# A change to a kernel

A Trainium2 kernel in Tile for eight cores. Each change is traced through the code before it is run; then its result is given, and at the end why.

## The inputs

From the reference program:

~~~python
D_MODEL = 1024
BATCH = 1
SEQ = 256
DEPTH = 1
DEC_BATCH = 1
DEC_SEQ = 2048
PAST_LEN = 128
D_MIX = D_MODEL
HEAD_DIM = 64
N_Q_HEADS = (D_MIX // 2) // HEAD_DIM
N_KV_HEADS = 2
Q_PER_KV = N_Q_HEADS // N_KV_HEADS
D_ATTN = N_Q_HEADS * HEAD_DIM
D_KV = N_KV_HEADS * HEAD_DIM
D_LRU = D_MIX - D_ATTN
N_LRU_BLOCKS = 8
LRU_BLOCK = D_LRU // N_LRU_BLOCKS
LRU_C = 8.0
CONV_W = 4
CONV_PAD = (2, 1)
D_IN = D_ATTN + 2 * D_KV + 2 * D_LRU
D_FF = 4 * D_MODEL
GRID_W = 64
ROPE_HALF = HEAD_DIM // 2
ROPE_THETA = 10000.0
Q_BLOCK = 128
EPS = 1e-6
kernel_name = "hymba_rglru_axial_gqa_encoder"
_drawn_inputs = setup_float32
def setup_float32(seed: int = 0) -> dict:
    key = jax.random.key(0)
    ks = jax.random.split(key, 20)
    f32 = jnp.float32
    def nrm(k, shape, scale):
        return jax.random.normal(k, shape, f32) * scale
    a0 = jax.random.uniform(ks[12], (DEPTH, 2, D_LRU), f32, minval=0.9, maxval=0.999)
    return {
        "x_prompt": nrm(ks[0], (BATCH, SEQ, D_MODEL), 1.0),
        "x_sample": nrm(ks[1], (DEC_BATCH, DEC_SEQ, D_MODEL), 1.0),
        "norm_mix_g": 1.0 + nrm(ks[2], (DEPTH, D_MODEL), 0.02),
        "w_in": nrm(ks[3], (DEPTH, D_MODEL, D_IN), D_MODEL ** -0.5),
        "q_norm_g": 1.0 + nrm(ks[4], (DEPTH, HEAD_DIM), 0.02),
        "k_norm_g": 1.0 + nrm(ks[5], (DEPTH, HEAD_DIM), 0.02),
        "conv_w": nrm(ks[6], (DEPTH, CONV_W, D_LRU), CONV_W ** -0.5),
        "conv_b": nrm(ks[7], (DEPTH, D_LRU), 0.01),
        "lru_wa": nrm(ks[8], (DEPTH, 2, N_LRU_BLOCKS, LRU_BLOCK, LRU_BLOCK), LRU_BLOCK ** -0.5),
        "lru_ba": nrm(ks[9], (DEPTH, 2, D_LRU), 0.01),
        "lru_wx": nrm(ks[10], (DEPTH, 2, N_LRU_BLOCKS, LRU_BLOCK, LRU_BLOCK), LRU_BLOCK ** -0.5),
        "lru_bx": nrm(ks[11], (DEPTH, 2, D_LRU), 0.01),
        "lru_lambda": jnp.log(a0) - jnp.log1p(-a0),
        "w_out": nrm(ks[13], (DEPTH, D_MIX, D_MODEL), D_MIX ** -0.5),
        "norm_mlp_g": 1.0 + nrm(ks[14], (DEPTH, D_MODEL), 0.02),
        "w_up": nrm(ks[15], (DEPTH, D_MODEL, D_FF), D_MODEL ** -0.5),
        "w_down": nrm(ks[16], (DEPTH, D_FF, D_MODEL), D_FF ** -0.5),
        "norm_final_g": 1.0 + nrm(ks[17], (D_MODEL,), 0.02),
    }
def setup_float32(seed=0):
    import zlib
    import numpy as np
    out = dict(_drawn_inputs(seed))
    spreads = {}
    factors = {'norm_mix_g': 4.647,
     'q_norm_g': 8.0,
     'k_norm_g': 8.0,
     'lru_ba': 36.691,
     'lru_bx': 33.948,
     'norm_mlp_g': 10.885,
     'norm_final_g': 8.213,
     'conv_b': 6.241}
    for name, (base, spread) in spreads.items():
        noise = np.random.default_rng([zlib.crc32(name.encode()), seed]).standard_normal(out[name].shape)
        drawn = base * np.exp(spread * noise) if base else spread * noise
        out[name] = __import__('jax').numpy.asarray(drawn.astype(out[name].dtype))
    for name, factor in factors.items():
        out[name] = (out[name] * factor).astype(out[name].dtype)
    return out
def setup_inputs():
    return {k: jnp.asarray(v).astype(jnp.bfloat16) for k, v in setup_float32(0).items()}
~~~

## The kernel

This version passes the check below. Parts that the changes do not touch are left out, as marked.

~~~python
import numpy as np
import ml_dtypes
import concourse.bass as bass
import concourse.tile as tile
from concourse import mybir
BF = mybir.dt.bfloat16
F32 = mybir.dt.float32
ALU = mybir.AluOpType
AF = mybir.ActivationFunctionType
X = mybir.AxisListType.X
ALL8 = ("core_a", "core_b", "hbm")
GROUPS = [list(range(8))]
EPS = 1e-6
# ... lines 14 to 40 left out
def kernel(tc, ins, outs):
# ... lines 42 to 56 left out
    xp_d = ins["x_prompt"][0]
# ... lines 58 to 63 left out
    def sp_t(dt=F32, n=1024):
        return PSP.tile([128, n], dt, name="sp", tag="sp")
    def mm_t(dt=F32, n=512):
        return PMM.tile([128, n], dt, name="mm", tag="mm")
    def acc_t():
        return PMM.tile([128, 512], F32, name="acc", tag="acc")
# ... lines 70 to 83 left out
    R = Region(144 * K, 207 * K)
    TOP = R
    xs = [R("xs%d" % a, [128, 1024], BF) for a in range(2)]
    ident = R("ident", [128, 128], BF)
    cmod = R("cmod", [128, 128], F32)
    misc = R("misc", [128, 384], BF)
    maskb = misc[:, 0:256].rearrange("p (c q) -> p c q", c=2)
    small = R("small", [128, 64], F32)
    st = R("st", [128, 32], F32)
    mhalf = R("mhalf", [128, 32], F32)
    ones = R("ones", [128, 128], BF)
    xq = R("xq", [128, 256], BF)
    catA = [R("catA%d" % a, [128, 4, 128], BF) for a in range(2)]
    catP = R("catP", [128, 4, 32], BF)
    catR = R("catR", [128, 4, 288], BF)
    mpad = R("mpad", [128, 128], BF)
    x1a = R("x1a", [128, 1024], F32)
    x1q = R("x1q", [128, 256], F32)
    h2a = R("h2a", [128, 1024], BF)
    h2q = R("h2q", [128, 256], BF)
    h2TA = R("h2TA", [128, 8, 160], BF)
    h2TB = R("h2TB", [128, 8, 128], BF)
    gml = R("gml", [128, 1024], BF)
    gmq = R("gmq", [128, 256], BF)
# ... lines 108 to 123 stand in the diff
    win_kv = W1("win_kv", [128, 8, 256], BF)
    win_xb = [W1("win_xb%d" % i, [128, 4, 512], BF) for i in range(2)]
    xpr = W1("xpr", [128, 1024], BF)
    rope = W1("rope", [128, 2, 3, 64], F32)
    cosg = W1("cosg", [128, 2, 2, 3, 64], F32)
    gqk = W1("gqk", [128, 2, 64], BF)
    gqf = W1("gqf", [128, 2, 64], F32)
    gmix = W1("gmix", [128, 8], BF)
    gmixf = W1("gmixf", [128, 8], F32)
    hT = [W1("hT%d" % a, [128, 8, n], BF) for a, n in enumerate((128, 128, 32))]
# ... lines 134 to 139 left out
    qtmp = [[W2("qt%d%d" % (i, j), [128, 512], F32) for j in range(4)] for i in range(2)]
    ktmp = [W3("kt%d" % j, [128, 384], F32) for j in range(4)]
    krow = W3("krow", [128, 3, 128], BF)
# ... lines 143 to 146 left out
    xcb = W3("xcb", [128, 2304], BF)
    thr = W3("thr", [128, 2304], F32)
    thi = W3("thi", [128, 2304], F32)
    ev = W3("ev", [128, 2304], F32)
    hbt = W3("hbt", [128, 2304], BF)
    hs = W3("hs", [64, 2304], BF)
    vec = W3("vec", [128, 8], BF)
    vecf = W3("vecf", [128, 8], F32)
    sp_ = W3("sp_", [128, 16], F32)
    wraw = W3("wraw", [128, 2, 64], BF)
    wab = W3("wab", [128, 128], BF)
    wxb = W3("wxb", [128, 128], BF)
    dcw = W3("dcw", [128, 2, 64], BF)
    esum = W3("esum", [128, 2, 64], BF)
    win_r = w_in.rearrange("(k p) n -> p k n", p=128)
    DVE, ACT, POOL, PE = mybir.EngineType.DVE, mybir.EngineType.Activation, mybir.EngineType.Pool, mybir.EngineType.PE
    gate = mybir.DependencyInfo(mybir.DependencyClass.Sync, mybir.DependencyReason.DATA)
    def gated(d, on):
        tc.add_manual_dep(d.ins, on.ins.name, gate, reason="keep the exchanges' DMA rings free")
    ms_ = tc.manual_schedule(engines={DVE, ACT, POOL, PE})
    ms_.__enter__()
    nc.sync.dma_start(out=xs[0][:], in_=xs_d[0:128])
# ... lines 169 to 177 stand in the diff
        nc.gpsimd.dma_start(out=vec[:, j:j + 1], in_=ins[nm][0].flatten().rearrange("(c o) -> c o", o=1))
    nc.gpsimd.dma_start(out=vec[0:64, 3:4], in_=ins["conv_b"][0].rearrange("(c o) -> c o", o=1))
    nc.gpsimd.dma_start(out=vec[:, 4:6], in_=ins["conv_w"][0].flatten().rearrange("(w x) -> x w", x=128))
    nc.gpsimd.dma_start(out=wraw[:, 0, :], in_=ins["lru_wa"][0].rearrange("d o c e -> (d o c) e"))
    nc.gpsimd.dma_start(out=wraw[:, 1, :], in_=ins["lru_wx"][0].rearrange("d o c e -> (d o c) e"))
    nc.gpsimd.dma_start(out=misc[:], in_=msk_d[:, :])
    nc.vector.memset(mhalf[:], -0.5)
    nc.vector.memset(small[:], 0.0)
    nc.vector.memset(st[:], 0.0)
# ... lines 187 to 193 stand in the diff
    nc.vector.memset(wxb[:], 0.0)
    nc.vector.memset(esum[:], 0.0)
    nc.vector.memset(xpd[:, 0:2], 0.0)
    nc.vector.memset(xpd[:, 2048:2052], 0.0)
    nc.vector.memset(xpd[:, 2306:2308], 0.0)
    nc.vector.memset(sp_[:, 7:8], 0.25)
    TN = (128, 128, 32)
    XS = (xs[0][:], xs[1][:], xpr[0:32, :])
    evx = []
    for a in range(3):
        n = TN[a]
        tp = (sp_t if a else mm_t)(BF, 1024)
        for k in range(8):
# ... lines 207 to 215 stand in the diff
    nc.vector.tensor_scalar(st[:, 4:7], st[:, 0:3], EPS, None, op0=ALU.mult)
    nc.gpsimd.tensor_tensor(st[:, 12:15], st[:, 0:3], mhalf[:, 0:3], op=ALU.pow)
    def rope_tab(eng, qk):
        if qk == 0:
            eng.tensor_scalar(gqf[:, 0, :], gqk[:, 0, :], 0.125, None, op0=ALU.mult)
        else:
            eng.tensor_copy(gqf[:, 1, :], gqk[:, 1, :])
        eng.tensor_tensor(cosg[:, qk, 0], rope[:, 0], gqf[:, qk, :].unsqueeze(1).to_broadcast([128, 3, 64]), op=ALU.mult)
        gsw = gqf[:, qk, :].rearrange("p (h s e) -> p h s e", h=2, s=2)
        o = cosg[:, qk, 1].rearrange("p a (h s e) -> p a h s e", h=2, s=2)
        i_ = rope[:, 1].rearrange("p a (h s e) -> p a h s e", h=2, s=2)
        for s in range(2):
            eng.tensor_tensor(o[:, :, :, s], i_[:, :, :, s], gsw[:, :, 1 - s].unsqueeze(1).to_broadcast([128, 3, 2, 16]), op=ALU.mult)
    rope_tab(nc.vector, 1)
    rope_tab(nc.gpsimd, 0)
    for a in range(3):
        nc.vector.tensor_scalar(diag[:, a, :], ident[:], st[:, 12 + a:13 + a], None, op0=ALU.mult)
    nc.scalar.activation(sp_[:, 0:1], vec[:, 2:3], AF.Abs)
# ... lines 234 to 239 stand in the diff
        cs = cosg[:, ti, 0, a0:a0 + A].unsqueeze(2).to_broadcast([128, A, H, 64])
        sn = cosg[:, ti, 1, a0:a0 + A]
        for hh in range(2):
            for s in range(2):
                b = 32 * hh + 16 * s
                eng.tensor_tensor(v4(t2)[:, :, :, b:b + 16], src[:, :, :, b + 16 - 32 * s:b + 32 - 32 * s],
# ... lines 246 to 253 stand in the diff
        nc.scalar.activation(sq[:, 0:f].rearrange("p (a h e) -> p a h e", a=A, h=H) if A > 1 else sq[:, 0:f], src if A > 1 else src.rearrange("p a h e -> p (a h e)"), AF.Square)
        nc.vector.tensor_reduce(ss, sq[:, 0:f].rearrange("p (h e) -> p h e", e=64), axis=X, op=ALU.add)
        e3 = st[:, 4 + a0:4 + a0 + A].unsqueeze(2).to_broadcast([128, A, H])
# ... lines 257 to 264 stand in the diff
        ss = small[:, sscol:sscol + H]
        nc.scalar.activation(raw[:, 0:f], src, AF.Copy)
        for h in range(H):
            nc.scalar.activation(sq[:, 64 * h:64 * h + 64], src[:, 64 * h:64 * h + 64], AF.Square, accum_out=small[:, sscol + h:sscol + h + 1])
        nc.gpsimd.tensor_scalar(ss, ss, 1.0 / 64, st[:, 4 + a0:5 + a0], op0=ALU.mult, op1=ALU.add)
        nc.gpsimd.tensor_tensor(ss, ss, mhalf[:, 0:H], op=ALU.pow)
        rope_math(nc.gpsimd, raw[:, 0:f].rearrange("p (a h e) -> p a h e", a=1, h=H), 1, H, 0, a0, t1, t2)
        nc.gpsimd.tensor_tensor(dst, t1[:, 0:f].rearrange("p (h e) -> p h e", e=64), ss.unsqueeze(2).to_broadcast([128, H, 64]), op=ALU.mult)
    pkv = sp_t()
    for a in range(2):
        for k in range(8):
            nc.tensor.matmul(pkv[:, 256 * a:256 * a + 256], hT[a][:, k, :], win_kv[:, k, :], start=(k == 0), stop=(k == 7))
    for k in range(8):
# ... lines 278 to 288 stand in the diff
        nc.tensor.matmul(p[:], hT[a][:, k, :], wq[:, k], start=(k == 0), stop=(k == 7))
    def q_transpose(a):
        H = 8 if a < 2 else 2
        tq = mm_t(BF, 512)
        for c in range(H // 2):
            nc.tensor.transpose(tq[:, 128 * c:128 * c + 128], qrows[a][:, 128 * c:128 * c + 128], ident[:])
        if a < 2:
# ... lines 296 to 329 stand in the diff
        for h in range(2):
            sl = slice(64 * h, 64 * h + 64)
# ... lines 332 to 355 stand in the diff
        lo = hi - n
        return t[:, hi:(lo if lo >= 0 else None):-1]
    lru_ev = []
    def lru_conv(ci):
        o, n = CH[ci]
        T_, s0, pb = (2048, o, 0) if ci < 4 else (256, 0, 2050)
        p = mm_t()
        for w2 in range(2):
# ... lines 364 to 389 stand in the diff
        p = mm_t()
        nc.tensor.matmul(p[0:64, 0:n], esum[:, 0, :], hbt[:, o:o + n], start=True, stop=False)
        nc.tensor.matmul(p[0:64, 0:n], esum[:, 1, :], rev(hbt, base, T_, s0, n), start=False, stop=True)
        nc.scalar.activation(hs[:, o:o + n], p[0:64, 0:n], AF.Copy, scale=0.5)
    def lru_return():
        with tc.collective(replica_groups=GROUPS, shared_outs=[recr[:]], sems=1, stream="lru") as cc:
            (r,) = cc.sems
            i = cc.remote_dma_broadcast_einops(recr[:, :, 0:256], hs[:, 0:2048], remote_sem=r, rearrange="R (p q) (S f) -> S (R p) q f", sizes={"q": 4, "S": 8})
            i += cc.remote_dma_broadcast_einops(recr[:, :, 256:288], hs[:, 2048:2304], remote_sem=r, rearrange="R (p q) (S f) -> S (R p) q f", sizes={"q": 4, "S": 8})
            cc.wait_inc(r, i, acquire=[recr[:]])
        nc.gpsimd.tensor_tensor(catR[:].rearrange("p q t -> p (q t)"), recr[:].rearrange("p q t -> p (q t)"), gy[:].rearrange("p q t -> p (q t)"), op=ALU.mult)
    yf2, yu2 = (t[:].rearrange("p q t -> p (q t)") for t in (yf, yu))
    def y_mm(q):
        p = mm_t()
        ch_mm(p, lambda k: win_y[:, k, :], q)
        nc.vector.tensor_tensor(yf[:, q, :], p[:, 0:288], rbc[:], op=ALU.mult)
    def y_poly():
        nc.scalar.activation(yu2, yf2, AF.Square)
        nc.gpsimd.tensor_scalar(yu2, yu2, GC0 * GC1, GC0, op0=ALU.mult, op1=ALU.add)
        nc.gpsimd.tensor_tensor(yu2, yu2, yf2, op=ALU.mult)
    def y_tanh():
        nc.scalar.activation(yu2, yu2, AF.Tanh)
        nc.vector.scalar_tensor_tensor(gy[:].rearrange("p q t -> p (q t)"), yu2, 1.0, yf2, op0=ALU.add, op1=ALU.mult)
    units = [(a, cp) for a in range(2) for cp in range(2)]
    def smax_piece(i):
        u, idx = i // 8, i % 8
        if u > 3:
            return
        a, cp = units[u]
        c, kq = idx // 4, idx % 4
# ... lines 420 to 433 stand in the diff
    def st_exp(u, kk):
        a, cp = units[u]
        sp = sp_t()
# ... lines 437 to 443 stand in the diff
        pt = pts[kk % 2]
        nc.scalar.activation(pt[:].rearrange("p g k f -> p (g k f)"), sp[:], AF.Exp)
        return pt
    def pv(u, kk, pt, acc):
        for k2 in range(2):
# ... lines 449 to 455 stand in the diff
        v = acc[:, 0:260].rearrange("p (g c e) -> p g c e", g=2, c=2)
        rc = small[:, 32 + 4 * (u % 2):36 + 4 * (u % 2)].rearrange("p (g c) -> p g c", g=2)
        nc.vector.reciprocal(rc.unsqueeze(3), v[:, :, :, 64:65])
        for g in range(2):
            nc.vector.tensor_tensor(ob[:, :, g, :], v[:, g, :, 0:64], rc[:, g, :].unsqueeze(2).to_broadcast([128, 2, 64]), op=ALU.mult)
    def unit_out(u):
        a, cp = units[u]
        ob = orow[u % 2]
        t = mm_t(BF, 256)
        for c in range(2):
            nc.tensor.transpose(t[:, 128 * c:128 * c + 128], ob[:, c].rearrange("p g e -> p (g e)"), ident[:])
        nc.vector.tensor_copy(catA[a][:, 2 * cp:2 * cp + 2, :], t[:].rearrange("p (c q) -> p c q", c=2))
    W2b = Region(late1, 207 * K)
    obp = W2b("orowp", [128, 2, 64], BF)
    pns = [W2b("pn%d" % g, [128, 256], BF) for g in range(2)]
    ptps = [W2b("ptp%d" % g, [128, 256], BF) for g in range(2)]
# ... lines 472 to 478 stand in the diff
        nc.scalar.activation(pns[g][:], p[:, 0:256], AF.Exp, bias=mx[:, 1:2])
    def pa_t(g):
        t = mm_t(BF, 256)
        for q in range(2):
            nc.tensor.transpose(t[:, 128 * q:128 * q + 128], pns[g][:, q:256:2], ident[:])
        nc.vector.tensor_copy(ptps[g][:], t[:])
    def pa_v():
        p = mm_t()
        for g in range(2):
            for q in range(2):
                nc.tensor.matmul(p[:, 65 * g:65 * g + 65], ptps[g][:, 128 * q:128 * q + 128], vpg[:, q, 65 * g:65 * g + 65], start=(q == 0), stop=(q == 1))
        v = p[:, 0:130].rearrange("p (i e) -> p i e", e=65)
        rc = small[:, 40:42]
        nc.vector.reciprocal(rc.unsqueeze(2), v[:, :, 64:65])
        nc.vector.tensor_tensor(obp[:], v[:, :, 0:64], rc.unsqueeze(2).to_broadcast([128, 2, 64]), op=ALU.mult)
    def pa_o():
# ... lines 495 to 532 stand in the diff
            for j in range(4):
                nc.tensor.matmul(p[32 * j:32 * j + 32, 0:128], hT[2][:, k, :], wq[:, k, j], start=(k == 0), stop=(k == 7))
        rope_pool(p[:, 0:128], 2, 2, qtmp[0], 24, q3(qrows[2][:, 0:128], 2))
    F = {}
# ... lines 537 to 583 stand in the diff
        for kk in range(8):
            pt = st_exp(u, kk)
            if kk == 0 and u:
                pv(u - 1, 7, pend, acc_prev)
                unit_norm(u - 1, acc_prev)
            elif kk > 0:
                if kk == 1:
                    if u:
                        unit_out(u - 1)
# ... lines 593 to 614 stand in the diff
    x1b = RL("x1b", [128, 1024], F32)
    h2b = RL("h2b", [128, 1024], BF)
    gfl = RL("gfl", [128, 1024], BF)
    gfq = RL("gfq", [128, 256], BF)
    yq = RL("yq", [128, 256], BF)
# ... lines 620 to 670 stand in the diff
        for b in range(2):
            for j in range(per):
                f = f0 + b * per + j
                for k in range(8):
                    nc.tensor.matmul(p[:, 512 * b + w * j:512 * b + w * j + w], wup[f // 2][:, k, 128 * (f % 2):128 * (f % 2) + 128], h2T[:, k, :], start=(k == 0), stop=(k == 7))
        for b in range(2):
            r_ = rl[b]
            n = per * w
            nc.scalar.activation(r_[:, 0:n], p[:, 512 * b:512 * b + n], AF.Relu)
            nc.vector.tensor_tensor(aT[:, f0 + b * per:f0 + b * per + per, :].rearrange("p f t -> p (f t)"), r_[:, 0:n], r_[:, 0:n], op=ALU.mult)
    for i in range(8):
        up_block(4 * i, 4, 160, h2TA, aTA, i)
    for i in range(4):
        up_block(8 * i, 8, 128, h2TB, aTB, i)
    def dn(k, h0, n):
        return wdn[k // 2][:, k % 2, h0:h0 + n]
    p = mm_t()
# ... lines 688 to 690 left out
    nc.vector.tensor_tensor(x1q[:], x1q[:], p[:, 0:256], op=ALU.add)
    rnorm(x1q[:], 256, gfq[:], yq[:], 54, True, jk[:, 0:256])
    for a in range(2):
        p = sp_t()
        aT = aTA if a == 0 else aTB
        for h in range(2):
            for k in range(32):
                nc.tensor.matmul(p[:, 512 * h:512 * h + 512], aT[:, k, 0:128], dn(k, 512 * h, 512), start=(k == 0), stop=(k == 31))
            nc.vector.tensor_tensor(x1[a][:, 512 * h:512 * h + 512], x1[a][:, 512 * h:512 * h + 512], p[:, 512 * h:512 * h + 512], op=ALU.add)
# ... lines 700 to 702 left out
    with tc.collective(replica_groups=GROUPS, shared_outs=[yqg[:]], sems=1, stream="kv") as cc:
        (r,) = cc.sems
        i = cc.remote_dma_broadcast_einops(yqg[:], yq[:], remote_sem=r, repeat="R p f -> S p R f")
        cc.wait_inc(r, i, acquire=[yqg[:]])
    for j in range(4):
        nc.sync.dma_start(out=outs[0][0].rearrange("(R t) d -> t R d", t=32)[:, :, 256 * j:256 * j + 256], in_=yqg[32 * j:32 * j + 32, :, :])
    for a in range(2):
        with tc.collective(replica_groups=GROUPS, shared_outs=[yg[a][:]], sems=1, stream="kv") as cc:
            (r,) = cc.sems
            i = cc.remote_dma_broadcast_einops(yg[a][:], h2[a][:], remote_sem=r, repeat="R p f -> S p R f")
            cc.wait_inc(r, i, acquire=[yg[a][:]])
# ... lines 714 to 717 left out
~~~

## The check

Each version is built for the chip and then run in the instruction-level simulator with its race detector on. The run must end, and the outputs must be finite and agree with the reference within bounds. A version can fail by a data race, a semaphore race, a deadlock, NaN or inf, wrong values, a read of memory that it has not written, or a refusal by the build. The simulator fills memory that was never written with NaN and refuses most reads of bytes that still belong to an earlier tile. Tile gives a tile its slot at its first write; tiles of one tag take their slots in the order in which the code first writes them, while other ready work may be reordered; a deadlock over slots is found when the kernel is built. The race detector takes semaphore waits and drains, with what follows from them, as order. Queue order serves between TensorE's matmuls and transposes, except in the row-tile case below; on another engine it does not order a compute instruction's write after an earlier compute instruction's read, whatever the distance. It also counts as data races, when nothing orders them, two engines on one PSUM bank and 32-partition quadrant, reads included; two matmuls from different row tiles of one tiling mode into one bank and quadrant; and two Pool instructions in which different Q7 cores both read or both write the same 16 partitions, the cores being counted from each operand's start partition. A wait on an engine's compute instruction covers its earlier compute instructions. Most reads of SBUF or PSUM bytes last written under another tensor's name are refused, padding included.

## Change 1, to the kernel above

~~~diff
--- before.py
+++ after.py
@@ -108,16 +108,18 @@
     aTA = R("aTA", [128, 32, 160], BF)
     rl = [R("rl%d" % i, [128, 640], F32) for i in range(2)]
     late0 = R.cur
-    kvs = R("kvs", [128, 548], BF)
+    ks = R("ks", [128, 288], BF)
+    vs = R("vs", [128, 260], BF)
     vps = R("vps", [128, 130], BF)
-    kvg = R("kvg", [128, 8, 548], BF)
+    kg = R("kg", [128, 8, 288], BF)
+    vg = R("vg", [128, 8, 260], BF)
     vpg = R("vpg", [128, 2, 130], BF)
     qT = [R("qT%d" % a, [128, 4, 128], BF) for a in range(2)]
     qTp = R("qTp", [128, 128], BF)
     pts = [R("pt%d" % i, [128, 2, 2, 256], BF) for i in range(2)]
     augs = [R("aug%d" % i, [128, 2, 128], BF) for i in range(2)]
     orow = [R("orow%d" % i, [128, 2, 2, 64], BF) for i in range(2)]
-    mxs = [R("mx%d" % i, [128, 32], F32) for i in range(2)]
+    mxs = [R("mx%d" % i, [128, 32], F32) for i in range(4)]
     late1 = R.cur
     win_q = W1("win_q", [128, 8, 512], BF)
     win_y = W1("win_y", [128, 8, 512], BF)
@@ -169,9 +171,11 @@
     nc.scalar.dma_start(out=ident[:], in_=eye_d[:, :])
     nc.sync.dma_start(out=xs[1][:], in_=xs_d[128:256])
     nc.scalar.dma_start(out=gmix[:], in_=ins["norm_mix_g"][0].rearrange("(k p) -> p k", p=128))
+    nc.sync.dma_start(out=xpr[0:32, :], in_=xp_d)
+    nc.scalar.dma_start(out=gqk[:, 1, :], in_=ins["k_norm_g"][0].partition_broadcast(128))
     nc.sync.dma_start(out=win_kv[:], in_=win_r[:, :, 512:768])
-    nc.scalar.dma_start(out=xpr[0:32, :], in_=xp_d)
-    nc.scalar.dma_start(out=gqk[:, 1, :], in_=ins["k_norm_g"][0].partition_broadcast(128))
+    for i in range(2):
+        nc.sync.dma_start(out=win_q[:, 4 * i:4 * i + 4, :], in_=win_r[:, 4 * i:4 * i + 4, 0:512])
     nc.gpsimd.dma_start(out=rope[:].rearrange("p a b c -> p (a b c)"), in_=rope_d[bass.ds(nc.gpsimd.partition_id(), 1), :, :].rearrange("o p f -> (o p) f"))
     nc.gpsimd.dma_start(out=gqk[:, 0, :], in_=ins["q_norm_g"][0].partition_broadcast(128))
     for j, nm in ((2, "lru_lambda"), (0, "lru_ba"), (1, "lru_bx")):
@@ -187,7 +191,7 @@
     nc.scalar.activation(small[:, 63:64], mhalf[:, 0:1], AF.Exp)
     nc.vector.memset(onesf[:], 1.0)
     nc.vector.memset(ones[:], 1.0)
-    nc.vector.memset(kvs[:, 288:548], 1.0)
+    nc.vector.memset(vs[:], 1.0)
     nc.vector.memset(vps[:], 1.0)
     nc.vector.memset(mpad[:], 0.0)
     nc.vector.memset(wab[:], 0.0)
@@ -207,9 +211,9 @@
             nc.tensor.transpose(tp[:, n * k:n * k + n], XS[a][:, 128 * k:128 * k + 128], ident[0:n, 0:n])
         nc.scalar.activation(junk[0:n, :], XS[a], AF.Square, accum_out=st[0:n, 16 + a:17 + a])
         evx.append(nc.vector.tensor_tensor(hT[a][:], tp[:, 0:8 * n].rearrange("p (k q) -> p k q", k=8), gmix[:].unsqueeze(2).to_broadcast([128, 8, n]), op=ALU.mult))
-    gated(nc.sync.dma_start(out=win_q[:], in_=win_r[:, :, 0:512]), evx[0])
     for i in range(2):
-        gated(nc.sync.dma_start(out=win_xb[i][:], in_=win_r[:, 4 * i:4 * i + 4, 768:1280]), evx[1])
+        gated(nc.sync.dma_start(out=win_xb[i][:], in_=win_r[:, 4 * i:4 * i + 4, 768:1280]), evx[i])
+    gated(nc.sync.dma_start(out=win_y[:], in_=win_r[:, :, 1280:1792]), evx[2])
     for j in range(1, 4):
         nc.vector.tensor_copy(st[32 * j:32 * j + 32, 18:19], st[0:32, 18:19])
     nc.vector.tensor_scalar(st[:, 0:3], st[:, 16:19], 1.0 / 1024, EPS, op0=ALU.mult, op1=ALU.add)
@@ -234,6 +238,20 @@
     nc.scalar.activation(sp_[:, 1:2], sp_[:, 0:1], AF.Exp, scale=-1.0)
     nc.scalar.activation(sp_[:, 2:3], sp_[:, 1:2], AF.Ln, bias=1.0)
     nc.scalar.activation(sp_[:, 15:16], sp_[:, 2:3], AF.Exp)
+    nc.vector.tensor_copy(vecf[:, 0:3], vec[:, 0:3])
+    nc.vector.tensor_copy(vecf[:, 4:6], vec[:, 4:6])
+    nc.vector.tensor_copy(vecf[0:64, 3:4], vec[0:64, 3:4])
+    nc.vector.tensor_copy(vecf[64:128, 3:4], vec[0:64, 3:4])
+    nc.vector.tensor_scalar(sp_[:, 3:4], vecf[:, 2:3], -1.0, 0.0, op0=ALU.mult, op1=ALU.max)
+    nc.vector.tensor_tensor(sp_[:, 4:5], sp_[:, 2:3], sp_[:, 3:4], op=ALU.add)
+    nc.vector.tensor_scalar(sp_[:, 5:6], sp_[:, 4:5], -4.0, None, op0=ALU.mult)
+    nc.vector.tensor_scalar(sp_[:, 6:7], sp_[:, 4:5], -8.0, None, op0=ALU.mult)
+    nc.vector.tensor_scalar(sp_[:, 8:10], vecf[:, 0:2], 0.5, None, op0=ALU.mult)
+    for h in range(2):
+        sl = slice(64 * h, 64 * h + 64)
+        nc.vector.tensor_copy(esum[sl, h, :], ident[sl, sl])
+        for w2 in range(2):
+            nc.vector.tensor_scalar(dcw[sl, w2, :], ident[sl, sl], vecf[sl, 4 + w2:5 + w2], None, op0=ALU.mult)
     def rope_math(eng, src, A, H, ti, a0, t1, t2):
         f = A * H * 64
         v4 = lambda t: t[:, 0:f].rearrange("p (a h e) -> p a h e", a=A, h=H)
@@ -246,8 +264,7 @@
                                   sn[:, :, b:b + 16].unsqueeze(2).to_broadcast([128, A, H, 16]), op=ALU.mult)
         eng.tensor_tensor(v4(t1), src, cs, op=ALU.mult)
         eng.tensor_tensor(t1[:, 0:f], t1[:, 0:f], t2[:, 0:f], op=ALU.add)
-    def rope_dve(src, A, H, ti, a0, tmp, sscol, dst):
-        raw, sq, t1, t2 = tmp
+    def rope_ss(src, A, H, a0, sq, sscol):
         AH = A * H
         f = AH * 64
         ss = small[:, sscol:sscol + AH]
@@ -257,8 +274,9 @@
         s3 = ss.rearrange("p (a h) -> p a h", a=A)
         nc.vector.scalar_tensor_tensor(s3, s3, 1.0 / 64, e3, op0=ALU.mult, op1=ALU.add)
         nc.gpsimd.tensor_tensor(ss, ss, mhalf[:, 0:AH], op=ALU.pow)
-        rope_math(nc.vector, src, A, H, ti, a0, t1, t2)
-        nc.vector.tensor_tensor(dst, t1[:, 0:f].rearrange("p (h e) -> p h e", e=64), ss.unsqueeze(2).to_broadcast([128, AH, 64]), op=ALU.mult)
+        return ss
+    def rope_fin(t1, ss, AH, dst):
+        nc.vector.tensor_tensor(dst, t1[:, 0:64 * AH].rearrange("p (h e) -> p h e", e=64), ss.unsqueeze(2).to_broadcast([128, AH, 64]), op=ALU.mult)
     def rope_pool(src, H, a0, tmp, sscol, dst):
         raw, sq, t1, t2 = tmp
         f = H * 64
@@ -278,11 +296,10 @@
         for j in range(4):
             nc.tensor.matmul(pkv[32 * j:32 * j + 32, 512:768], hT[2][:, k, :], win_kv[:, k, :], start=(k == 0), stop=(k == 7))
     pk3 = pkv[:, 0:768].rearrange("p (a f) -> p a f", f=256)
-    rope_dve(pk3[:, :, 0:128].rearrange("p a (h e) -> p a h e", h=2), 3, 2, 1, 0, ktmp, 0, krow[:].rearrange("p a (h e) -> p (a h) e", e=64))
-    nc.vector.tensor_tensor(kvs[:, 288:548].rearrange("p (a g e) -> p a g e", a=2, g=2)[:, :, :, 0:64],
-                            pk3[:, 0:2, 128:256].rearrange("p a (g e) -> p a g e", g=2),
-                            st[:, 12:14].unsqueeze(2).unsqueeze(3).to_broadcast([128, 2, 2, 64]), op=ALU.mult)
-    nc.vector.tensor_scalar(vps[:].rearrange("p (g e) -> p g e", g=2)[:, :, 0:64], pk3[:, 2, 128:256].rearrange("p (g e) -> p g e", g=2), st[:, 14:15], None, op0=ALU.mult)
+    pk = pk3[:, :, 0:128].rearrange("p a (h e) -> p a h e", h=2)
+    ssk = rope_ss(pk, 3, 2, 0, ktmp[1], 0)
+    rope_math(nc.vector, pk, 3, 2, 1, 0, ktmp[2], ktmp[3])
+    rope_fin(ktmp[2], ssk, 6, krow[:].rearrange("p a (h e) -> p (a h) e", e=64))
     wq = win_q[:].rearrange("p k (g c d) -> p k c g d", g=2, c=4)
     qrows = [W3("qrow%d" % a, [128, 512], BF) for a in range(3)]
     def q_mm(p, a, k):
@@ -296,34 +313,44 @@
             nc.vector.tensor_copy(qT[a][:].rearrange("p c t -> p (c t)"), tq[:])
         else:
             nc.vector.tensor_copy(qTp[:], tq[:, 0:128])
+    def ch_mm(p, w, q):
+        for a, o in enumerate((0, 128, 256)):
+            for k in range(8):
+                nc.tensor.matmul(p[:, o:o + TN[a]], w(k)[:, q:512:4], hT[a][:, k, :], start=(k == 0), stop=(k == 7))
     q3 = lambda t, H: t.rearrange("p (h e) -> p h e", e=64)
     pq0 = sp_t(F32, 512)
-    for k in range(6):
+    for k in range(8):
         q_mm(pq0, 0, k)
+    ssq = rope_ss(pq0[:].rearrange("p (a h e) -> p a h e", a=1, h=8), 1, 8, 0, qtmp[0][1], 8)
     tk = mm_t(BF, 384)
     for a, n in ((0, 128), (1, 128), (2, 32)):
         nc.tensor.transpose(tk[:, 128 * a:128 * a + n], krow[0:n, a, :], ident[0:n, 0:n])
-    nc.vector.tensor_copy(kvs[:, 0:288], tk[:, 0:288])
-    with tc.collective(replica_groups=GROUPS, shared_outs=[kvg[:], vpg[:]], sems=1, stream="kv") as cc:
+    nc.vector.tensor_copy(ks[:], tk[:, 0:288])
+    with tc.collective(replica_groups=GROUPS, shared_outs=[kg[:]], sems=1, stream="kv") as cc:
         (r,) = cc.sems
-        i = cc.remote_dma_broadcast_einops(kvg[:], kvs[:], remote_sem=r, repeat="R p f -> S p R f")
+        i = cc.remote_dma_broadcast_einops(kg[:], ks[:], remote_sem=r, repeat="R p f -> S p R f")
+        cc.wait_inc(r, i, acquire=[kg[:]])
+    nc.vector.tensor_tensor(vs[:].rearrange("p (a g e) -> p a g e", a=2, g=2)[:, :, :, 0:64],
+                            pk3[:, 0:2, 128:256].rearrange("p a (g e) -> p a g e", g=2),
+                            st[:, 12:14].unsqueeze(2).unsqueeze(3).to_broadcast([128, 2, 2, 64]), op=ALU.mult)
+    nc.vector.tensor_scalar(vps[:].rearrange("p (g e) -> p g e", g=2)[:, :, 0:64], pk3[:, 2, 128:256].rearrange("p (g e) -> p g e", g=2), st[:, 14:15], None, op0=ALU.mult)
+    rope_math(nc.vector, pq0[:].rearrange("p (a h e) -> p a h e", a=1, h=8), 1, 8, 0, 0, qtmp[0][2], qtmp[0][3])
+    rope_fin(qtmp[0][2], ssq, 8, q3(qrows[0][:], 8))
+    with tc.collective(replica_groups=GROUPS, shared_outs=[vg[:], vpg[:]], sems=1, stream="v") as cc:
+        (r,) = cc.sems
+        i = cc.remote_dma_broadcast_einops(vg[:], vs[:], remote_sem=r, repeat="R p f -> S p R f")
         i += cc.remote_dma_broadcast_einops(vpg[:], vps[0:32], remote_sem=r, repeat="R (p q) f -> S (R p) q f", sizes={"q": 2})
-        cc.wait_inc(r, i, acquire=[kvg[:], vpg[:]])
-    for k in range(6, 8):
-        q_mm(pq0, 0, k)
+        cc.wait_inc(r, i, acquire=[vg[:], vpg[:]])
     bp = mm_t()
     for a, (o, n) in enumerate(((0, 128), (128, 128), (256, 32))):
         nc.tensor.matmul(bp[:, o:o + n], onesf[0:n, :], diag[0:n, a, 0:n], start=True, stop=True)
     nc.scalar.activation(rbc[:], bp[:, 0:288], AF.Copy)
-    rope_dve(pq0[:].rearrange("p (a h e) -> p a h e", a=1, h=8), 1, 8, 0, 0, qtmp[0], 8, q3(qrows[0][:], 8))
-    def ch_mm(p, w, q):
-        for a, o in enumerate((0, 128, 256)):
-            for k in range(8):
-                nc.tensor.matmul(p[:, o:o + TN[a]], w(k)[:, q:512:4], hT[a][:, k, :], start=(k == 0), stop=(k == 7))
     for q in range(4):
         p = sp_t(F32, 512) if q % 2 else mm_t()
         ch_mm(p, lambda k: win_xb[k // 4][:, k % 4, :], q)
         nc.vector.tensor_tensor(xbs[:, q, :], p[:, 0:288], rbc[:], op=ALU.mult)
+        if q == 1:
+            q_transpose(0)
     with tc.collective(replica_groups=GROUPS, shared_outs=[xpd[:]], sems=1, stream="lru") as cc:
         (r,) = cc.sems
         i = 0
@@ -332,24 +359,11 @@
             i += cc.remote_dma_broadcast_einops(xpd[sl, 2 - h:2050 - h], xbs[:, :, 0:256], remote_sem=r, rearrange="R (S p) q f -> S (p q) (R f)")
             i += cc.remote_dma_broadcast_einops(xpd[sl, 2052 - h:2308 - h], xbs[:, :, 256:288], remote_sem=r, rearrange="R (S p) q f -> S (p q) (R f)")
         cc.wait_inc(r, i, acquire=[xpd[:]])
-    q_transpose(0)
-    nc.gpsimd.tensor_copy(vecf[:, 0:3], vec[:, 0:3])
-    nc.gpsimd.tensor_copy(vecf[:, 4:6], vec[:, 4:6])
-    nc.gpsimd.tensor_copy(vecf[0:64, 3:4], vec[0:64, 3:4])
-    nc.gpsimd.tensor_copy(cmod[:], misc[:, 256:384])
-    nc.vector.tensor_copy(vecf[64:128, 3:4], vec[0:64, 3:4])
-    nc.vector.tensor_scalar(sp_[:, 3:4], vecf[:, 2:3], -1.0, 0.0, op0=ALU.mult, op1=ALU.max)
-    nc.vector.tensor_tensor(sp_[:, 4:5], sp_[:, 2:3], sp_[:, 3:4], op=ALU.add)
-    nc.vector.tensor_scalar(sp_[:, 5:6], sp_[:, 4:5], -4.0, None, op0=ALU.mult)
-    nc.vector.tensor_scalar(sp_[:, 6:7], sp_[:, 4:5], -8.0, None, op0=ALU.mult)
-    nc.vector.tensor_scalar(sp_[:, 8:10], vecf[:, 0:2], 0.5, None, op0=ALU.mult)
     for h in range(2):
         sl = slice(64 * h, 64 * h + 64)
         nc.vector.tensor_copy(wab[sl, sl], wraw[sl, 0, :])
         nc.vector.tensor_copy(wxb[sl, sl], wraw[sl, 1, :])
-        nc.vector.tensor_copy(esum[sl, h, :], ident[sl, sl])
-        for w2 in range(2):
-            nc.vector.tensor_scalar(dcw[sl, w2, :], ident[sl, sl], vecf[sl, 4 + w2:5 + w2], None, op0=ALU.mult)
+    nc.gpsimd.tensor_copy(cmod[:], misc[:, 256:384])
     CH = [(0, 512), (512, 512), (1024, 512), (1536, 512), (2048, 256)]
     def rev(t, base, L_, s0, n, off=0):
         hi = base + L_ - 1 - s0 + off
@@ -364,26 +378,25 @@
             nc.tensor.matmul(p[0:64, 0:n], dcw[:, w2, :], xpd[:, pb + s0 + 2 * w2:pb + s0 + 2 * w2 + n], start=(w2 == 0), stop=(w2 == 1))
             nc.tensor.matmul(p[64:128, 0:n], dcw[:, w2, :], rev(xpd, pb, T_, s0, n, 2 * w2), start=(w2 == 0), stop=(w2 == 1))
         lru_ev.append(nc.scalar.activation(xcb[:, o:o + n], p[:, 0:n], AF.Identity, bias=vecf[:, 3:4]))
-    def lru_gate(ci, gi):
+    def lru_gates(ci):
         o, n = CH[ci]
-        wt, dst = ((wab, thr), (wxb, thi))[gi]
-        p = mm_t()
-        nc.tensor.matmul(p[:, 0:n], wt[:], xcb[:, o:o + n], start=True, stop=True)
-        nc.scalar.activation(dst[:, o:o + n], p[:, 0:n], AF.Tanh, bias=sp_[:, 8 + gi:9 + gi], scale=0.5)
-        if gi == 1:
-            nc.gpsimd.tensor_tensor(thi[:, o:o + n], thi[:, o:o + n], xcb[:, o:o + n], op=ALU.mult)
-            nc.gpsimd.tensor_tensor(thi[:, o:o + n], thi[:, o:o + n], xcb[:, o:o + n], op=ALU.add)
-    def lru_exp(ci):
-        o, n = CH[ci]
+        p = sp_t()
+        for gi, wt in enumerate((wab, wxb)):
+            nc.tensor.matmul(p[:, 512 * gi:512 * gi + n], wt[:], xcb[:, o:o + n], start=True, stop=True)
+        for gi, dst in ((1, thi), (0, thr)):
+            nc.scalar.activation(dst[:, o:o + n], p[:, 512 * gi:512 * gi + n], AF.Tanh, bias=sp_[:, 8 + gi:9 + gi], scale=0.5)
+        nc.gpsimd.tensor_tensor(thi[:, o:o + n], thi[:, o:o + n], xcb[:, o:o + n], op=ALU.mult)
+        nc.gpsimd.tensor_tensor(thi[:, o:o + n], thi[:, o:o + n], xcb[:, o:o + n], op=ALU.add)
         nc.scalar.activation(ev[:, o:o + n], thr[:, o:o + n], AF.Exp, bias=sp_[:, 6:7], scale=sp_[:, 6:7])
         nc.scalar.activation(thr[:, o:o + n], thr[:, o:o + n], AF.Exp, bias=sp_[:, 5:6], scale=sp_[:, 5:6])
     def lru_sqrt():
         nc.scalar.activation(ev[:], ev[:], AF.Sqrt, bias=sp_[:, 7:8], scale=-0.25)
         for o, n in CH:
             nc.gpsimd.tensor_tensor(ev[:, o:o + n], ev[:, o:o + n], thi[:, o:o + n], op=ALU.mult)
-    def lru_scan():
-        for o, n in ((0, 2048), (2048, 256)):
-            nc.vector.tensor_tensor_scan(out=hbt[:, o:o + n], data0=thr[:, o:o + n], data1=ev[:, o:o + n], initial=0.0, op0=ALU.mult, op1=ALU.add)
+    def lru_scan(ci):
+        o, n = CH[ci]
+        nc.vector.tensor_tensor_scan(out=ev[:, o:o + n], data0=thr[:, o:o + n], data1=ev[:, o:o + n], initial=ev[:, o - 1:o] if 0 < ci < 4 else 0.0, op0=ALU.mult, op1=ALU.add)
+        nc.scalar.activation(hbt[:, o:o + n], ev[:, o:o + n], AF.Copy)
     def lru_sum(ci):
         o, n = CH[ci]
         base, T_, s0 = (0, 2048, o) if ci < 4 else (2048, 256, 0)
@@ -420,14 +433,15 @@
         p = sp_t()
         for g in range(2):
             sl = slice(64 * g, 64 * g + 64)
-            nc.tensor.matmul(p[:, 512 * g:512 * g + 512], qT[a][sl, 2 * cp + c, :], kvg[sl, 2 * kq:2 * kq + 2, 0:256], start=True, stop=True)
-        nc.vector.tensor_reduce(mxs[u % 2][:, 0:16].rearrange("p (g c k) -> p g c k", g=2, c=2)[:, :, c, kq:kq + 1].rearrange("p g o -> p (g o)"),
+            nc.tensor.matmul(p[:, 512 * g:512 * g + 512], qT[a][sl, 2 * cp + c, :], kg[sl, 2 * kq:2 * kq + 2, 0:256], start=True, stop=True)
+        nc.vector.tensor_reduce(mxs[u][:, 0:16].rearrange("p (g c k) -> p g c k", g=2, c=2)[:, :, c, kq:kq + 1].rearrange("p g o -> p (g o)"),
                                 p[:].rearrange("p (g f) -> p g f", g=2), axis=X, op=ALU.max)
-    def aug_make(u):
-        mx = mxs[u % 2]
+    def aug_dve(u):
+        mx = mxs[u]
         nc.vector.tensor_reduce(mx[:, 16:20], mx[:, 0:16].rearrange("p (g k) -> p g k", k=4), axis=X, op=ALU.max)
         mp3 = mpad[:].rearrange("p (g c) -> p g c", g=2)[:, :, 0:2]
         nc.vector.tensor_scalar(mp3, mx[:, 16:20].rearrange("p (g c) -> p g c", g=2), -1.0, None, op0=ALU.mult)
+    def aug_pe(u):
         tm = mm_t(BF, 128)
         nc.tensor.transpose(tm[:], mpad[:], ident[:])
         nc.vector.tensor_tensor(augs[u % 2][:], tm[:].unsqueeze(1).to_broadcast([128, 2, 128]), maskb, op=ALU.mult)
@@ -437,7 +451,7 @@
         for k2 in range(2):
             for g in range(2):
                 sl = slice(64 * g, 64 * g + 64)
-                nc.tensor.matmul(sp[:, 512 * g + 256 * k2:512 * g + 256 * k2 + 256], kvg[sl, kk, 128 * k2:128 * k2 + 128], qT[a][sl, 2 * cp:2 * cp + 2, :], start=True, stop=False)
+                nc.tensor.matmul(sp[:, 512 * g + 256 * k2:512 * g + 256 * k2 + 256], kg[sl, kk, 128 * k2:128 * k2 + 128], qT[a][sl, 2 * cp:2 * cp + 2, :], start=True, stop=False)
             for g in range(2):
                 sl = slice(64 * g, 64 * g + 64)
                 nc.tensor.matmul(sp[:, 512 * g + 256 * k2:512 * g + 256 * k2 + 256], ones[sl, :], augs[u % 2][sl], start=False, stop=True)
@@ -449,7 +463,7 @@
             for g in range(2):
                 for c in range(2):
                     i = 2 * g + c
-                    nc.tensor.matmul(acc[:, 65 * i:65 * i + 65], pt[:, g, k2, 128 * c:128 * c + 128], kvg[:, kk, 288 + 130 * k2 + 65 * g:288 + 130 * k2 + 65 * g + 65],
+                    nc.tensor.matmul(acc[:, 65 * i:65 * i + 65], pt[:, g, k2, 128 * c:128 * c + 128], vg[:, kk, 130 * k2 + 65 * g:130 * k2 + 65 * g + 65],
                                      start=(kk == 0 and k2 == 0 and i == 0), stop=(kk == 7 and k2 == 1 and i == 3))
     def unit_norm(u, acc):
         ob = orow[u % 2]
@@ -472,7 +486,7 @@
     def pa_s(g):
         sl = slice(64 * g, 64 * g + 64)
         p = mm_t()
-        nc.tensor.matmul(p[:, 0:256], qTp[sl, :], kvg[sl, :, 256:288], start=True, stop=True)
+        nc.tensor.matmul(p[:, 0:256], qTp[sl, :], kg[sl, :, 256:288], start=True, stop=True)
         mx = small[:, 44 + 2 * g:46 + 2 * g]
         nc.vector.reduce_max(mx[:, 0:1], p[:, 0:256], axis=X)
         nc.vector.tensor_scalar(mx[:, 1:2], mx[:, 0:1], -1.0, None, op0=ALU.mult)
@@ -495,38 +509,29 @@
         t = mm_t(BF, 128)
         nc.tensor.transpose(t[:], obp[:].rearrange("p g e -> p (g e)"), ident[:])
         nc.vector.tensor_copy(catP[:], t[:].rearrange("p (c t) -> p c t", c=4))
+    mcount = [0]
+    def smax_next(n=1):
+        for _ in range(n):
+            smax_piece(mcount[0])
+            mcount[0] += 1
     pq1 = acc_t()
-    m = 0
     for k in range(0, 8, 2):
-        smax_piece(m)
-        m += 1
+        smax_next()
         q_mm(pq1, 1, k)
         q_mm(pq1, 1, k + 1)
     rope_pool(pq1[:], 8, 1, qtmp[1], 16, q3(qrows[1][:], 8))
-    for ci in range(2):
-        smax_piece(m)
-        m += 1
-        lru_conv(ci)
-        smax_piece(m)
-        m += 1
-        lru_gate(ci, 0)
-        lru_gate(ci, 1)
-        lru_exp(ci)
-    aug_make(0)
-    for ci in range(2, 3):
-        smax_piece(m)
-        m += 1
-        lru_conv(ci)
-        smax_piece(m)
-        m += 1
-        lru_gate(ci, 0)
-        lru_gate(ci, 1)
-        lru_exp(ci)
-    gated(nc.sync.dma_start(out=win_y[:], in_=win_r[:, :, 1280:1792]), evx[2])
-    nc.sync.dma_start(out=gml[:], in_=ins["norm_mlp_g"][0].partition_broadcast(128))
-    for j in range(4):
-        nc.sync.dma_start(out=gmq[32 * j:32 * j + 32, :], in_=ins["norm_mlp_g"][0][256 * j:256 * j + 256].partition_broadcast(32))
-        nc.sync.dma_start(out=xq[32 * j:32 * j + 32, :], in_=xp_d[:, 256 * j:256 * j + 256])
+    lru_conv(0)
+    smax_next(2)
+    lru_conv(1)
+    lru_gates(0)
+    smax_next(2)
+    aug_dve(0)
+    lru_conv(2)
+    lru_gates(1)
+    smax_next()
+    aug_pe(0)
+    lru_gates(2)
+    smax_next()
     def qp_():
         p = mm_t()
         for k in range(8):
@@ -537,47 +542,106 @@
     def put(u, kk, f, *a):
         F.setdefault((u, kk), []).append((f, a))
     put(0, 0, lru_conv, 3)
-    put(0, 1, lru_gate, 3, 0)
-    put(0, 1, lru_gate, 3, 1)
+    put(0, 1, lru_gates, 3)
     put(0, 2, lru_conv, 4)
-    put(0, 2, lru_exp, 3)
-    put(0, 3, lru_gate, 4, 0)
-    put(0, 3, lru_gate, 4, 1)
-    put(0, 4, lru_exp, 4)
-    put(0, 4, q_transpose, 1)
+    put(0, 2, smax_next)
+    put(0, 3, lru_gates, 4)
+    put(0, 3, q_transpose, 1)
+    put(0, 4, smax_next)
     put(0, 5, qp_)
+    put(0, 6, lambda: late_loads())
     put(0, 6, y_mm, 0)
-    put(1, 2, y_mm, 1)
-    put(1, 3, q_transpose, 2)
-    put(1, 4, y_mm, 2)
-    put(1, 6, y_mm, 3)
-    put(1, 7, lru_sqrt)
-    put(2, 0, y_poly)
-    put(2, 2, pa_s, 0)
-    put(2, 3, pa_s, 1)
-    put(2, 4, pa_t, 0)
-    put(2, 4, pa_t, 1)
-    put(2, 5, pa_v)
-    put(2, 6, pa_o)
-    put(2, 4, y_tanh)
-    put(2, 6, lru_scan)
+    put(0, 7, lru_sqrt)
+    put(1, 1, y_mm, 1)
+    put(1, 2, q_transpose, 2)
+    put(1, 3, y_mm, 2)
+    put(1, 5, y_mm, 3)
+    put(1, 6, y_poly)
     for ci in range(5):
-        put(3, 1 + ci, lru_sum, ci)
-    put(3, 5, lru_return)
+        put(1, 2 + ci, lru_scan, ci)
+        put(2, ci, lru_sum, ci)
+    put(2, 2, y_tanh)
+    put(2, 4, lru_return)
+    put(2, 5, pa_s, 0)
+    put(2, 6, pa_s, 1)
+    put(2, 7, pa_t, 0)
+    put(3, 0, pa_t, 1)
+    put(3, 1, pa_v)
+    put(3, 2, pa_o)
+    put(3, 3, lambda: w_out_half(0, 0, 0))
+    put(3, 4, lambda: w_out_half(0, 0, 1))
+    put(3, 5, lambda: w_out_half(0, 1, 0))
+    put(3, 6, lambda: w_out_half(0, 1, 1))
+    put(3, 7, lambda: w_out_prompt())
+    on = lru_ev[0]
     def late_loads():
-        on = lru_ev[0]
         woutA = M.tile([128, 4, 1024], BF, name="woutA", offset=64 * K)
         woutL = M.tile([128, 4, 1024], BF, name="woutL", offset=72 * K)
         gated(nc.sync.dma_start(out=woutA[:].rearrange("(g d) c n -> g d c n", g=2)[0], in_=w_out[0:256].rearrange("(c d) n -> d c n", d=64)), on)
         gated(nc.sync.dma_start(out=woutA[:].rearrange("(g d) c n -> g d c n", g=2)[1], in_=w_out[256:512].rearrange("(c d) n -> d c n", d=64)), on)
         gated(nc.sync.dma_start(out=woutL[:], in_=w_out[512:1024].rearrange("(x q) n -> x q n", q=4)), on)
+        gated(nc.sync.dma_start(out=gml[:], in_=ins["norm_mlp_g"][0].partition_broadcast(128)), on)
+        for j in range(4):
+            gated(nc.sync.dma_start(out=gmq[32 * j:32 * j + 32, :], in_=ins["norm_mlp_g"][0][256 * j:256 * j + 256].partition_broadcast(32)), on)
+            gated(nc.sync.dma_start(out=xq[32 * j:32 * j + 32, :], in_=xp_d[:, 256 * j:256 * j + 256]), on)
+        wout.extend((woutA, woutL))
+    def late_wup():
         wup_r = w_up.rearrange("(k p) n -> p k n", p=128)
         wup = []
         for f in range(16):
             t = M.tile([128, 8, 256], BF, name="wup%d" % f, offset=4 * K * f)
             gated(nc.sync.dma_start(out=t[:], in_=wup_r[:, :, 256 * f:256 * f + 256]), on)
             wup.append(t)
-        return woutA, woutL, wup
+        return wup
+    wout = []
+    def wo(k, h0, n):
+        return wout[k // 4][:, k % 4, h0:h0 + n]
+    def rnorm(xt, nfree, g, out, col, combine, jk_):
+        s = small[:, col:col + 1]
+        nc.scalar.activation(jk_, xt, AF.Square, accum_out=s)
+        if combine:
+            p = mm_t()
+            nc.tensor.matmul(p[:, 0:1], cmod[:], s, start=True, stop=True)
+            s = p[:, 0:1]
+        nc.vector.tensor_scalar(small[:, col + 1:col + 2], s, 1.0 / 1024, EPS, op0=ALU.mult, op1=ALU.add)
+        nc.gpsimd.tensor_tensor(small[:, col + 1:col + 2], small[:, col + 1:col + 2], mhalf[:, 0:1], op=ALU.pow)
+        nc.vector.scalar_tensor_tensor(out, xt, small[:, col + 1:col + 2], g, op0=ALU.mult, op1=ALU.mult)
+    x1 = [x1a, None]
+    h2 = [h2a, None]
+    hold = {}
+    def w_out_half(a, h, part):
+        if part == 0:
+            hold[0] = mm_t()
+        p = hold[0]
+        for k in range(4 * part, 4 * part + 4):
+            lh = catA[a][:, k, :] if k < 4 else catR[:, k - 4, 128 * a:128 * a + 128]
+            nc.tensor.matmul(p[:], lh, wo(k, 512 * h, 512), start=(k == 0), stop=(k == 7))
+        if part:
+            hs_ = slice(512 * h, 512 * h + 512)
+            nc.vector.tensor_tensor(x1[a][:, hs_], p[:], xs[a][:, hs_], op=ALU.add)
+            if h:
+                rnorm(x1[a][:], 1024, gml[:], h2[a][:], 48 + 2 * a, False, h2[a][:])
+    def w_out_tr(a):
+        t = mm_t(BF, 1024)
+        for k in range(8):
+            nc.tensor.transpose(t[:, 128 * k:128 * k + 128], h2[a][:, 128 * k:128 * k + 128], ident[:])
+        dst = (h2TA if a == 0 else h2TB)[:, :, 0:128]
+        for i in range(2):
+            eng = nc.vector.tensor_copy if i else nc.scalar.copy
+            eng(dst[:, 4 * i:4 * i + 4, :], t[:, 512 * i:512 * i + 512].rearrange("p (k q) -> p k q", k=4))
+    def w_out_prompt():
+        p = mm_t()
+        for k in range(8):
+            lh = catP[:, k, :] if k < 4 else catR[:, k - 4, 256:288]
+            for j in range(4):
+                nc.tensor.matmul(p[32 * j:32 * j + 32, 0:256], lh, wo(k, 256 * j, 256), start=(k == 0), stop=(k == 7))
+        nc.vector.tensor_tensor(x1q[:], p[:, 0:256], xq[:], op=ALU.add)
+        rnorm(x1q[:], 256, gmq[:], h2q[:], 52, True, h2q[:])
+    def w_out_prompt_tr():
+        t = mm_t(BF, 256)
+        for b in range(2):
+            nc.tensor.transpose(t[:, 128 * b:128 * b + 128], h2q[:, 128 * b:128 * b + 128], ident[:])
+        nc.vector.tensor_copy(h2TA[:, :, 128:160].rearrange("p (j b) t -> p b j t", b=2), t[:].rearrange("p (b j t) -> p b j t", b=2, j=4))
     pend = None
     for u in range(4):
         acc_prev = acc if u else None
@@ -593,22 +657,23 @@
                     acc = acc_t()
                 pv(u, kk - 1, pend, acc)
             pend = pt
-            smax_piece(m)
-            m += 1
+            if kk == 6 and u < 3:
+                aug_dve(u + 1)
             if kk == 7 and u < 3:
-                aug_make(u + 1)
+                aug_pe(u + 1)
+            smax_next()
             for f, a_ in F.get((u, kk), ()):
                 f(*a_)
     pv(3, 7, pend, acc)
     unit_norm(3, acc)
     unit_out(3)
     ms_.__exit__(None, None, None)
-    woutA, woutL, wup = late_loads()
+    wup = late_wup()
     wdn_r = w_dn.rearrange("(k p) n -> p k n", p=128)
     wdn = []
     for f in range(16):
         t = M.tile([128, 2, 1024], BF, name="wdn%d" % f, offset=80 * K + 4 * K * f)
-        nc.sync.dma_start(out=t[:], in_=wdn_r[:, 2 * f:2 * f + 2, :])
+        gated(nc.sync.dma_start(out=t[:], in_=wdn_r[:, 2 * f:2 * f + 2, :]), on)
         wdn.append(t)
     RL = Region(late0, 207 * K)
     aTB = RL("aTB", [128, 32, 128], BF)
@@ -620,51 +685,16 @@
     jk = RL("jk", [128, 1024], BF)
     nf = ins["norm_final_g"]
     nf = nf[:] if not isinstance(nf, bass.AP) else nf
-    nc.sync.dma_start(out=gfl[:], in_=nf.partition_broadcast(128))
+    gated(nc.sync.dma_start(out=gfl[:], in_=nf.partition_broadcast(128)), on)
     for j in range(4):
-        nc.sync.dma_start(out=gfq[32 * j:32 * j + 32, :], in_=nf[256 * j:256 * j + 256].partition_broadcast(32))
-    def rnorm(xt, nfree, g, out, col, combine, jk_):
-        s = small[:, col:col + 1]
-        nc.scalar.activation(jk_, xt, AF.Square, accum_out=s)
-        if combine:
-            p = mm_t()
-            nc.tensor.matmul(p[:, 0:1], cmod[:], s, start=True, stop=True)
-            s = p[:, 0:1]
-        nc.vector.tensor_scalar(small[:, col + 1:col + 2], s, 1.0 / 1024, EPS, op0=ALU.mult, op1=ALU.add)
-        nc.gpsimd.tensor_tensor(small[:, col + 1:col + 2], small[:, col + 1:col + 2], mhalf[:, 0:1], op=ALU.pow)
-        nc.vector.scalar_tensor_tensor(out, xt, small[:, col + 1:col + 2], g, op0=ALU.mult, op1=ALU.mult)
-    x1 = [x1a, x1b]
-    h2 = [h2a, h2b]
-    def wo(k, h0, n):
-        return (woutA if k < 4 else woutL)[:, k % 4, h0:h0 + n]
-    def w_out_sample(a):
-        p = sp_t()
-        for k in (0, 1, 2, 3, 4, 5, 6, 7):
-            lh = catA[a][:, k, :] if k < 4 else catR[:, k - 4, 128 * a:128 * a + 128]
-            for h in range(2):
-                nc.tensor.matmul(p[:, 512 * h:512 * h + 512], lh, wo(k, 512 * h, 512), start=(k == 0), stop=(k == 7))
-        nc.vector.tensor_tensor(x1[a][:], p[:], xs[a][:], op=ALU.add)
-        rnorm(x1[a][:], 1024, gml[:], h2[a][:], 48 + 2 * a, False, h2[a][:])
-        t = mm_t(BF, 1024)
-        for k in range(8):
-            nc.tensor.transpose(t[:, 128 * k:128 * k + 128], h2[a][:, 128 * k:128 * k + 128], ident[:])
-        dst = (h2TA if a == 0 else h2TB)[:, :, 0:128]
-        nc.vector.tensor_copy(dst, t[:].rearrange("p (k q) -> p k q", k=8))
-    def w_out_prompt():
-        p = mm_t()
-        for k in range(8):
-            lh = catP[:, k, :] if k < 4 else catR[:, k - 4, 256:288]
-            for j in range(4):
-                nc.tensor.matmul(p[32 * j:32 * j + 32, 0:256], lh, wo(k, 256 * j, 256), start=(k == 0), stop=(k == 7))
-        nc.vector.tensor_tensor(x1q[:], p[:, 0:256], xq[:], op=ALU.add)
-        rnorm(x1q[:], 256, gmq[:], h2q[:], 52, True, h2q[:])
-        t = mm_t(BF, 256)
-        for b in range(2):
-            nc.tensor.transpose(t[:, 128 * b:128 * b + 128], h2q[:, 128 * b:128 * b + 128], ident[:])
-        nc.vector.tensor_copy(h2TA[:, :, 128:160].rearrange("p (j b) t -> p b j t", b=2), t[:].rearrange("p (b j t) -> p b j t", b=2, j=4))
-    w_out_prompt()
-    w_out_sample(0)
-    w_out_sample(1)
+        gated(nc.sync.dma_start(out=gfq[32 * j:32 * j + 32, :], in_=nf[256 * j:256 * j + 256].partition_broadcast(32)), on)
+    x1[1], h2[1] = x1b, h2b
+    w_out_tr(0)
+    w_out_prompt_tr()
+    for h in range(2):
+        for part in range(2):
+            w_out_half(1, h, part)
+    w_out_tr(1)
     def up_block(f0, nf_, w, h2T, aT, i):
         p = sp_t()
         per = nf_ // 2
~~~

### Trace

1. Inventory, in diff order.
 - R: `kvs` becomes `ks` (288) and `vs` (260). `kvg` becomes `kg` and `vg`. `mxs` grows from 2 to 4.
 - Loads: `xpr` moves to sync, `win_q` splits into two ungated halves, `win_xb` is gated on `evx[i]`, `win_y` moves early.
 - The `vecf`, `sp_`, `esum`, `dcw` setup moves up, to DVE.
 - `rope_dve` splits into `rope_ss`, `rope_math`, `rope_fin`.
 - The K/V exchange becomes two, streams "kv" and "v".
 - `q_transpose(0)` moves to `q == 1`. `lru_gates` uses one two-bank sp tile. The scan is chunked, in place in `ev`, with an ACT copy to `hbt`.
 - `aug_make` splits, `smax_next` counts pieces, and the `put` table is rewritten.
 - `late_loads` runs at (0,6). `w_out_half` and `w_out_prompt` run inside unit 3, and the transposes follow the loop.

2. Does R still fit 63 KiB (64512 bytes)? From `xs` to `gmq` the sum is 26624. `aTA` adds 10240 and `rl` 5120, so late0 is 41984 in. Then ks 576, vs 520, vps 260, kg 4608, vg 4160, vpg 520, qT 2048, qTp 256, pts 4096, augs 1024, orow 1024, mx 512 make 19604, so late1 is 61588. `W2b` needs 256+1024+1024 = 2304 against 2924 left. Rounding the tiles to 32 bytes costs 76 more. It fits.

3. Are the bytes of `ks`, `vs`, `kg`, `vg` written under their own names? `vs[:]` is memset to 1.0, then `[:, :, :, 0:64]` is overwritten, leaving the ones column at 64. `ks[:]` takes `tk[:, 0:288]`, written by transposes of widths 128, 128 and 32. The broadcasts fill `kg` and `vg` whole. `pv` indexes `130*k2 + 65*g + 65`, at most 260. `pa_s` reads `kg[sl, :, 256:288]`. All are covered by acquires.

4. Do the moved DVE setup lines find their sources? `vec` columns come from the gpsimd loads above, `sp_[:, 2:3]` from the ACT Ln just above, `esum` was memset earlier, and `ident` is loaded. `dcw[sl, w2]` covers both halves. The first readers, `lru_conv(0)` and `lru_gates(0)`, come later. `ktmp[0]` and its like in the old tuple were never written by `rope_dve` either.

5. sp slots, with program order kept on PE, ACT, DVE and Pool by the manual schedule: `pkv` is last read by the `vps` tensor_scalar, `pq0` by `rope_math`. Both precede the q=1 and q=3 sp tiles. No older sp tile has an accessor behind a newer tile that would need its slot. The tk, bp and q_transpose mm tiles are each read before the next mm tile is written.

6. Could the softmax pieces come too late for the maxima? The prelude does 4, then 2, then 2, which is 8 before `aug_dve(0)`, and 10 by the loop. In u=0, kk 0 to 5 add 6 and the two `put` extras add 2, giving 18 before `aug_dve(1)`, which needs 16. u=1: 20+6 = 26 against 24. u=2: 28+6 = 34 against 32. Piece 16 first reads `qT[1]`: kk=0..4 issue 10, 11, 12+13, 14, 15+16, and 16 is at (0,4), after `q_transpose(1)` at (0,3). With four `mxs` no running-ahead piece overwrites a live maximum. `aug_pe(u+1)` writes the other `augs` buffer.

7. LRU chain. `lru_gates(4)` is at (0,3), before `lru_sqrt` at (0,7). Scans run at (1,2) to (1,6); `lru_sum(0)` at (2,0) reads chunk 0 and, reversed, chunk 3, already copied to `hbt`. Chunk ci=1 starts with `initial=ev[:, 511:512]`, the last column of scan 0; ci=4 (o=2048) starts at 0.0. Is the in-place output a hazard? Output and `data1` are the same elements at the same positions, so each is read before its own write. The initial is a same-engine read after write, which the Trainium skill (VectorE) says the drain does not protect. The bytes lie in one tile that Tile tracks, so a semaphore is generated. The skill also names a pointer scalar for `tensor_tensor_scan`. The start partitions agree.

8. The gates: `p[:, 512*gi:...]` puts the two groups in separate banks, each with start=True, so neither clears the other's bits. `thr` is written before `ev` reads it, and ACT overwrites `thr` last.

9. Does `late_loads` at (0,6) overwrite live bytes? It places 16 KiB at 64K to 80K. W2's printed tiles are eight of 2 KiB, exactly 16 KiB, and wup and wdn sit at 0 to 64K and 80K to 144K. That fits W2 at 64K, but the region bounds are among the left-out lines. `qtmp[0]` is last touched by `qp_` at (0,5) and `qtmp[1]` by the pq1 rope_pool, both earlier in program order, so the new tiles wait on releases that arrive. SP is outside the manual engines, so its stall blocks no compute engine in a circle. `wout` is filled before `wo` at (3,3), and `on` is set after `lru_conv(0)`.

10. Unit 3's output work. `catA[0]` is finished by `unit_out(1)` at (2,1), `catR` by `lru_return` at (2,4), `catP` by `pa_o` at (3,2). `gy` is made by `y_tanh` at (2,2) after `y_poly` at (1,6) and `y_mm(3)` at (1,5). `gml`, `gmq`, `xq` are loaded in `late_loads`. `cmod` was copied on Pool.

11. Is `hold[0]` lost between halves? It is written at (3,3) and finished at (3,4). Between them only sp and acc tiles appear, and no other matmul enters its bank, so k=4..7 add to k=0..3. The same holds for (3,5) and (3,6). After the loop the halves are adjacent.

12. `w_out_tr` reads one bank from two engines: `nc.scalar.copy` takes t[:, 0:512] and the DVE copy takes the rest of the same 2 KiB. Unordered, that would be a bank conflict, reads included. Both read the same PSUM tile, and Tile's bank-level tracking orders same-bank accesses of two engines within a tensor. The same mechanism covers ACT Square and DVE `rope_math` on `pkv` and `pq0`.

13. Remaining places. Small columns 48 to 53 do not meet 32 to 47. `x1b` and `h2b` are set in the lists before `w_out_half(1, ...)`. `pa_s`, `pa_t`, `pa_v`, `pa_o` keep their order, and `qTp` comes from (1,2) after `qp_`. The streams run in the same order on every core, and each collective has its own sem.

14. No fault followed to a failure. The riskiest access is the early `woutA`/`woutL` load over the q scratch, closed by `put(0, 5, qp_)` standing before `put(0, 6, lambda: late_loads())`. What remains open is the unseen region bounds and the new stream name. The forecast is a pass.

Verdict before the run: it passes the check (chance of passing: 79 in 100).

### Result

The version passed the check.

## Why change 1 passed

A near version deadlocked:

~~~text
concourse.bass_interp.DeadlockException: Deadlock detected!
Tile woutA_662 (needed by I-664, InstDMACopy from kernel.py::579) is waiting for a slot of tag 'offset=65536 bytes=8192 bufs=1 align_bytes=32' of pool 'mem' (bufs=1); live tiles on the bytes of that tag's free slots: qt01_170, qt02_171, qt03_172.
Tile wup2_1719 (needed by I-1720, InstDMACopy from kernel.py::592) is waiting for a slot of tag 'offset=8192 bytes=4096 bufs=1 align_bytes=32' of pool 'mem' (bufs=1); live tiles on the bytes of that tag's free slots: win_y_149.
[cut]
~~~

From that version to this one:

~~~diff
--- before.py
+++ after.py
@@ -550,4 +550,5 @@
     put(0, 4, smax_next)
     put(0, 5, qp_)
+    put(0, 6, lambda: late_loads())
     put(0, 6, y_mm, 0)
     put(0, 7, lru_sqrt)
@@ -584,5 +585,5 @@
             gated(nc.sync.dma_start(out=gmq[32 * j:32 * j + 32, :], in_=ins["norm_mlp_g"][0][256 * j:256 * j + 256].partition_broadcast(32)), on)
             gated(nc.sync.dma_start(out=xq[32 * j:32 * j + 32, :], in_=xp_d[:, 256 * j:256 * j + 256]), on)
-        return woutA, woutL
+        wout.extend((woutA, woutL))
     def late_wup():
         wup_r = w_up.rearrange("(k p) n -> p k n", p=128)
@@ -593,7 +594,7 @@
             wup.append(t)
         return wup
-    woutA, woutL = late_loads()
+    wout = []
     def wo(k, h0, n):
-        return (woutA if k < 4 else woutL)[:, k % 4, h0:h0 + n]
+        return wout[k // 4][:, k % 4, h0:h0 + n]
     def rnorm(xt, nfree, g, out, col, combine, jk_):
         s = small[:, col:col + 1]
~~~

The easiest place to break is the moment `woutA` and `woutL` take over the bytes of the q scratch. `woutA` sits at `offset=64 * K`, and the message lists qt01, qt02 and qt03 as live there. Those are `qtmp[0]` tiles, and their last use in program order is `rope_pool(p[:, 0:128], 2, 2, qtmp[0], ...)` inside `qp_`, put at (0,5).

In the near version `woutA, woutL = late_loads()` stood before the unit loop, so the loads came earlier in program order than the call of `qp_`. The DMA into `woutA` then needed a slot whose holders still had an access to come. The same message lists a `wup2` waiting on live `win_y`; the passing version still calls `late_wup()` after the loop, past the last `y_mm`.

Here `put(0, 6, lambda: late_loads())` issues the loads after `qp_`, so the releases of `qtmp` can come first. `wout.extend((woutA, woutL))` and `wout[k // 4]` let `wo`, defined earlier, find the tiles by (3,3). The deciding rule is the settled one on slots: a tile takes its slot at its first write, and a cycle is found when the kernel is built. The message names the tiles; that the waiting load blocked `qp_` through the order of the code is likely, not printed.

On a chip. No chip run of this version is shown, and a pass in the simulator leaves that open.

The trace in hindsight. The forecast was right. Step 9 decided it: it placed the `woutA` load after the last use of `qtmp[0]` at (0,5). Its account of W2 as eight tiles at 64K rested on left-out region lines; the message supports it for three of the four `qtmp[0]` tiles, listing qt01 to qt03 as live on the bytes of the slot at 65536. Its ground "SP is outside the manual engines, so its stall blocks no compute engine in a circle" is false as a safeguard: in the near version the load was on the same sync queue and the build still deadlocked. The places (0,5) and (0,6) given to the two `put` calls protect, not the queue; the order of the `put` lines themselves does not matter, since `F` is keyed by place. The recount of step 2 (19604, late1 at 61588) and the piece counts of step 6 stand. The pass settles its doubts on the region bounds and the stream name.

To carry over. When a load into reused bytes is moved earlier, find the last access in program order to every tile on those bytes and check that the load's first write comes after it.
